# Rebalanced work across engines in the final normalisation of the down projection and in the per-pair Q/K preparation of the differential attention

A Trainium2 kernel in raw Bass, reviewed for correctness before it was run.

## The reference

~~~python
import math
import jax, jax.numpy as jnp
from jax import lax
import numpy as np
D_MODEL = 1024
BATCH = 1
SEQ = 1024
DEPTH = 1
MIX_WIDTH = D_MODEL
SGU_WIDTH = MIX_WIDTH // 2
SGU_GROUPS = 8
SGU_GROUP_DIM = SGU_WIDTH // SGU_GROUPS
CHUNK = 128
DIFF_WIDTH = MIX_WIDTH - SGU_WIDTH
DIFF_HEADS = 4
DIFF_HEAD_DIM = DIFF_WIDTH // (2 * DIFF_HEADS)
DIFF_V_DIM = 2 * DIFF_HEAD_DIM
Q_BLOCK = 128
REL_BUCKETS = 32
REL_MAX_DIST = 128
PEER_HEADS = 8
PEER_N_KEYS = 128
PEER_EXPERTS = PEER_N_KEYS * PEER_N_KEYS
PEER_TOPK = 16
PEER_KEY_DIM = 256
PEER_HALF = PEER_KEY_DIM // 2
PEER_TOKEN_BLOCK = 128
IN_COLS = 2 * SGU_WIDTH + 3 * DIFF_WIDTH
N_ADA = 6
EPS = 1e-6
kernel_name = "hybrid_sgu_diffattn_peer_block"
def rms_norm(x, g):
    xf = x.astype(jnp.float32)
    y = xf * lax.rsqrt(jnp.mean(xf * xf, axis=-1, keepdims=True) + EPS)
    return (y * g.astype(jnp.float32)).astype(x.dtype)
def layer_norm(x, g, b):
    xf = x.astype(jnp.float32)
    mu = jnp.mean(xf, axis=-1, keepdims=True)
    var = jnp.mean(jnp.square(xf - mu), axis=-1, keepdims=True)
    y = (xf - mu) * lax.rsqrt(var + EPS)
    return (y * g.astype(jnp.float32) + b.astype(jnp.float32)).astype(x.dtype)
def rel_bucket(dist):
    n = jnp.maximum(dist, 0)
    max_exact = REL_BUCKETS // 2
    nf = jnp.maximum(n, 1).astype(jnp.float32)
    large = max_exact + (jnp.log(nf / max_exact) / math.log(REL_MAX_DIST / max_exact)
                         * (REL_BUCKETS - max_exact)).astype(jnp.int32)
    large = jnp.minimum(large, REL_BUCKETS - 1)
    return jnp.where(n < max_exact, n, large)
def spatial_gating(u, v, ln_g, ln_b, w_s, b_s):
    B, S, _ = v.shape
    v = layer_norm(v, ln_g, ln_b)
    nc = S // CHUNK
    vc = v.reshape(B, nc, CHUNK, SGU_GROUPS, SGU_GROUP_DIM)
    w = w_s * jnp.tril(jnp.ones((CHUNK, CHUNK), w_s.dtype))
    mixed = jnp.einsum('gts,bcsgd->bctgd', w, vc) + b_s.T[None, None, :, :, None]
    return u * mixed.reshape(B, S, SGU_WIDTH)
def diff_attention(q, k, v, rel_bias, lam, subln_g, lam_init):
    B, S = q.shape[:2]
    nq = S // Q_BLOCK
    scale = DIFF_HEAD_DIM ** -0.5
    qb = q.reshape(B, nq, Q_BLOCK, DIFF_HEADS, 2, DIFF_HEAD_DIM).transpose(1, 0, 2, 3, 4, 5)
    k_pos = jnp.arange(S)
    def block(args):
        q_blk, i = args
        q_pos = i * Q_BLOCK + jnp.arange(Q_BLOCK)
        dist = q_pos[:, None] - k_pos[None, :]
        bias = rel_bias[rel_bucket(dist)].astype(jnp.float32)
        logits = jnp.einsum('bqhcd,bkhcd->bhcqk', q_blk, k).astype(jnp.float32) * scale
        logits = logits + bias.transpose(2, 0, 1)[None, :, None]
        logits = jnp.where((dist >= 0)[None, None, None], logits, -jnp.inf)
        p = jax.nn.softmax(logits, axis=-1)
        attn = p[:, :, 0] - lam * p[:, :, 1]
        return jnp.einsum('bhqk,bkhe->bqhe', attn.astype(v.dtype), v)
    out = lax.map(block, (qb, jnp.arange(nq)))
    out = out.transpose(1, 0, 2, 3, 4).reshape(B, S, DIFF_HEADS, DIFF_V_DIM)
    out = rms_norm(out, subln_g) * (1.0 - lam_init)
    return out.reshape(B, S, DIFF_HEADS * DIFF_V_DIM)
def peer(h, w_query, sub_keys, expert_u, expert_v):
    B, S, D = h.shape
    T = B * S
    hf = h.reshape(T, D)
    q = (hf @ w_query).reshape(T, PEER_HEADS, 2, PEER_HALF)
    scores = jnp.einsum('thcd,hcnd->thcn', q, sub_keys).astype(jnp.float32)
    s1, i1 = lax.top_k(scores[:, :, 0], PEER_TOPK)
    s2, i2 = lax.top_k(scores[:, :, 1], PEER_TOPK)
    cand_s = (s1[..., :, None] + s2[..., None, :]).reshape(T, PEER_HEADS, PEER_TOPK * PEER_TOPK)
    cand_i = (i1[..., :, None] * PEER_N_KEYS + i2[..., None, :]).reshape(T, PEER_HEADS, PEER_TOPK * PEER_TOPK)
    top_s, pos = lax.top_k(cand_s, PEER_TOPK)
    idx = jnp.take_along_axis(cand_i, pos, axis=-1)
    gates = jax.nn.softmax(top_s, axis=-1).astype(h.dtype)
    nb = T // PEER_TOKEN_BLOCK
    def block(args):
        x_b, idx_b, g_b = args
        u = expert_u[idx_b]
        act = jax.nn.gelu(jnp.einsum('thkd,td->thk', u, x_b))
        vv = expert_v[idx_b]
        return jnp.einsum('thk,thkd->td', g_b * act, vv)
    out = lax.map(block, (hf.reshape(nb, PEER_TOKEN_BLOCK, D),
                          idx.reshape(nb, PEER_TOKEN_BLOCK, PEER_HEADS, PEER_TOPK),
                          gates.reshape(nb, PEER_TOKEN_BLOCK, PEER_HEADS, PEER_TOPK)))
    return out.reshape(B, S, D)
def setup_inputs(seed: int = 0) -> dict:
    key = jax.random.key(seed)
    ks = jax.random.split(key, 20)
    f32 = jnp.float32
    D = D_MODEL
    nrm = lambda k, shape, s: jax.random.normal(k, shape, f32) * s
    return {
        "x": nrm(ks[0], (BATCH, SEQ, D), 1.0),
        "c": nrm(ks[1], (BATCH, D), 1.0),
        "w_ada": nrm(ks[2], (DEPTH, D, N_ADA * D), 0.5 * D ** -0.5),
        "b_ada": nrm(ks[3], (DEPTH, N_ADA * D), 0.01),
        "norm_g": 1.0 + nrm(ks[4], (DEPTH, 4, D), 0.05),
        "w_in": nrm(ks[5], (DEPTH, D, IN_COLS), D ** -0.5),
        "sgu_ln_g": 1.0 + nrm(ks[6], (DEPTH, SGU_WIDTH), 0.05),
        "sgu_ln_b": nrm(ks[7], (DEPTH, SGU_WIDTH), 0.01),
        "sgu_w": nrm(ks[8], (DEPTH, SGU_GROUPS, CHUNK, CHUNK), CHUNK ** -0.5),
        "sgu_b": 1.0 + nrm(ks[9], (DEPTH, SGU_GROUPS, CHUNK), 0.1),
        "diff_lambda": nrm(ks[10], (DEPTH, 4, DIFF_HEAD_DIM), 0.1),
        "diff_subln_g": 1.0 + nrm(ks[11], (DEPTH, DIFF_V_DIM), 0.05),
        "rel_bias": nrm(ks[12], (REL_BUCKETS, DIFF_HEADS), 0.5),
        "w_out": nrm(ks[13], (DEPTH, MIX_WIDTH, D), MIX_WIDTH ** -0.5),
        "peer_w_query": nrm(ks[14], (DEPTH, D, PEER_HEADS * PEER_KEY_DIM), D ** -0.5),
        "peer_sub_keys": nrm(ks[15], (DEPTH, PEER_HEADS, 2, PEER_N_KEYS, PEER_HALF), PEER_HALF ** -0.5),
        "peer_u": nrm(ks[16], (DEPTH, PEER_EXPERTS, D), D ** -0.5),
        "peer_v": nrm(ks[17], (DEPTH, PEER_EXPERTS, D), D ** -0.5),
    }
def reference(x, c, w_ada, b_ada, norm_g, w_in, sgu_ln_g, sgu_ln_b, sgu_w, sgu_b,
              diff_lambda, diff_subln_g, rel_bias, w_out, peer_w_query, peer_sub_keys,
              peer_u, peer_v):
    B, S, D = x.shape
    for l in range(DEPTH):
        mod = (jax.nn.silu(c) @ w_ada[l] + b_ada[l]).reshape(B, N_ADA, D)
        shift1, scale1, gate1, shift2, scale2, gate2 = [mod[:, i, None, :] for i in range(N_ADA)]
        h = rms_norm(x, norm_g[l, 0]) * (1.0 + scale1) + shift1
        z = h @ w_in[l]
        zs = jax.nn.gelu(z[..., :2 * SGU_WIDTH])
        a_out = spatial_gating(zs[..., :SGU_WIDTH], zs[..., SGU_WIDTH:],
                               sgu_ln_g[l], sgu_ln_b[l], sgu_w[l], sgu_b[l])
        zd = z[..., 2 * SGU_WIDTH:]
        q = zd[..., :DIFF_WIDTH].reshape(B, S, DIFF_HEADS, 2, DIFF_HEAD_DIM)
        k = zd[..., DIFF_WIDTH:2 * DIFF_WIDTH].reshape(B, S, DIFF_HEADS, 2, DIFF_HEAD_DIM)
        v = zd[..., 2 * DIFF_WIDTH:].reshape(B, S, DIFF_HEADS, DIFF_V_DIM)
        lam_init = 0.8 - 0.6 * math.exp(-0.3 * l)
        lp = diff_lambda[l].astype(jnp.float32)
        lam = jnp.exp(jnp.sum(lp[0] * lp[1])) - jnp.exp(jnp.sum(lp[2] * lp[3])) + lam_init
        b_out = diff_attention(q, k, v, rel_bias, lam, diff_subln_g[l], lam_init)
        y = jnp.concatenate([a_out, b_out], axis=-1) @ w_out[l]
        x = x + gate1 * rms_norm(y, norm_g[l, 1])
        h = rms_norm(x, norm_g[l, 2]) * (1.0 + scale2) + shift2
        y = peer(h, peer_w_query[l], peer_sub_keys[l], peer_u[l], peer_v[l])
        x = x + gate2 * rms_norm(y, norm_g[l, 3])
    return x
_drawn_inputs = setup_inputs
def setup_inputs(seed=0):
    import zlib
    import numpy as np
    out = dict(_drawn_inputs(seed))
    spreads = {}
    factors = {'sgu_ln_b': 5.417}
    for name, (base, spread) in spreads.items():
        noise = np.random.default_rng([zlib.crc32(name.encode()), seed]).standard_normal(out[name].shape)
        drawn = base * np.exp(spread * noise) if base else spread * noise
        out[name] = __import__('jax').numpy.asarray(drawn.astype(out[name].dtype))
    for name, factor in factors.items():
        out[name] = (out[name] * factor).astype(out[name].dtype)
    return out
~~~

## The kernel before

This version passed the check below.

Parts that the change does not touch are left out, as marked.

~~~python
import math
import concourse.bass as bass
from concourse import mybir
from contextlib import ExitStack
import numpy as np
F32 = mybir.dt.float32
F32R = mybir.dt.float32r
U32 = mybir.dt.uint32
I32 = mybir.dt.int32
ALU = mybir.AluOpType
ACT = mybir.ActivationFunctionType
AX = mybir.AxisListType
P = 128
D = 1024
DC = D // P
S = 1024
TT = S // P
HALF = 512
HEADS = 8
TOPK = 16
NKEY = 128
HC = 2 * HEADS
ETILES = NKEY
NQ = HC
LOWEST = -3.0e38
GT = 8
GBLK = 32
EPS = 1e-6
# ... lines 29 to 43 left out
def route_and_up(nc, h_hi, h_lo, stage, columns, ident, cols, keys_t, v_cols, v_in, a_in, scores, act_d, gate_d):
    with ExitStack() as ctx:
        sb = lambda n, s, d=F32: ctx.enter_context(nc.sbuf_tensor(n, s, d))
        sem = lambda n: ctx.enter_context(nc.semaphore(n))
# ... lines 48 to 79 left out
        ps_g = ctx.enter_context(nc.psum_tensor("ps_g", [P, GT, 2, NKEY], F32))
# ... lines 81 to 160 left out
        def _(act):
            def queries(u):
                for b in range(2):
                    n = 2 * u + b
                    if not isint(n) or n > 0:
                        act.wait_ge(raw_in[1 - b], 16 * (u + 1 + b))
                        act.wait_ge(up_done, n)
                        nc.scalar.activation(c_hi[:, 1 - b], raw[:, 1 - b], ACT.Copy).then_inc(hi_done, 1)
                    act.wait_ge(up_done, n + 1)
                    act.wait_ge(sc_mm, 2 * u)
                    nc.scalar.activation(res[:, b], ps_up[:, b], ACT.Copy).then_inc(res_done, 1)
                for c in range(2):
                    act.wait_ge(sc_mm, 2 * u + c + 1)
                    act.wait_ge(sc_stored[c], 16 * u)
                    act.wait_ge(head_read, u)
                    nc.scalar.activation(sc_out[:, c], ps_s[:, c], ACT.Copy).then_inc(sc_copied, 1)
            queries(0)
            with loop(nc, act, 1, HEADS) as u:
                queries(u)
            def gates_hi(s, v, q):
# ... lines 181 to 183 left out
                nc.scalar.activation(g_buf[:, :, GT * q:GT * q + GT], ps_g[:, :, 0].rearrange("p t n -> p n t"),
                                     ACT.Copy).then_inc(g_half, 1)
            def quarter(s, v):
                first, last = (isint(v) and v == i for i in (0, 3))
                for q in range(4):
# ... lines 189 to 192 left out
                    if not isint(n) or n + 1 <= last_n:
                        act.wait_ge(raw_in[1 - b], 16 * (k + NQ // 2 + 1 + b))
                        act.wait_ge(up_done, n)
                        nc.scalar.activation(c_hi[:, 1 - b], raw[:, 1 - b], ACT.Copy).then_inc(hi_done, 1)
                    if isint(v) and v == 0 and q == 0:
                        act.wait_ge(tile_routed, s + 1)
# ... lines 199 to 278 left out
        def _(pool):
# ... lines 280 to 282 left out
            def quarter(s, v):
                for q in range(4):
                    g = 16 * s + 4 * v + q
                    pool.wait_ge(eq_ready, g + 1)
                    for i, part in enumerate((gate_hi, gate_lo)):
                        t0 = GT * 4 * v + GT * q
                        col = part[:, bass.ds(t0, GT)].bitcast(F32).unsqueeze(2).to_broadcast([P, GT, NKEY])
                        nc.gpsimd.tensor_tensor(second_gate[:, q % 2, :, i], second_hot[:, q % 2], col, ALU.mult).then_inc(p_ready, 1)
            supersteps(pool, quarter)
        @block.vector
        def _(dve):
# ... lines 294 to 390 left out
            def gates_lo(g, q):
                dve.wait_ge(g_half, g + 1)
                out = g_buf[:, :, GT * q:GT * q + GT]
                nc.vector.tensor_tensor(out, ps_g[:, :, 1].rearrange("p t n -> p n t"), out, ALU.add).then_inc(g_copied, 1)
            def final_quarter(s, v):
                g = 16 * s + 4 * v
# ... lines 397 to 444 left out
                    if first and q == 3:
                        gates_lo(g - 1, 2)
                ch.reset()
            def token_tile(s):
                quarter(s, 0)
                with loop(nc, dve, 1, 4) as v:
                    quarter(s, v)
                dve.sem_inc(tile_routed, 1)
                gates_lo(16 * s + 15, 3)
            token_tile(0)
            with loop(nc, dve, 1, TT - 1) as s:
                token_tile(s)
            quarter(TT - 1, 0)
            with loop(nc, dve, 1, 3) as v:
                quarter(TT - 1, v)
            quarter(TT - 1, 3)
GROUP = 4
NGROUP = ETILES // GROUP
def down_and_finish(nc, stage, act_d, gate_d, v_cols, v_in, a_in, x_mid, gain, out):
    with ExitStack() as ctx:
        sb = lambda n, s, d=F32: ctx.enter_context(nc.sbuf_tensor(n, s, d))
        sem = lambda n: ctx.enter_context(nc.semaphore(n))
        a_raw = stage[:, 0:2 * S].rearrange("p (b t) -> p b t", b=2)
        v_raw = stage[:, 2 * D:4 * D].rearrange("p (b n) -> p b n", b=2)
        g_raw = sb("g_raw", [P, S // GBLK, GROUP, GBLK])
        v_hi = sb("v_hi", [P, 2, GROUP, D], F32R)
        v_lo = sb("v_lo", [P, 2, GROUP, D], F32R)
        c_hi = sb("coef_hi", [P, 2, GROUP, S], F32R)
        c_lo = sb("coef_lo", [P, 2, GROUP, S], F32R)
        acc = sb("acc", [P, TT, D])
        ss = sb("y_ss", [P, TT])
        rs = sb("y_rs", [P, TT])
        rr = sb("y_rr", [P, TT])
        eps = sb("y_eps", [P, 1])
        ps = ctx.enter_context(nc.psum_tensor("ps_y", [P, 4, 2, HALF], F32))
        g_in = sem("g_in")
        coef, coef_hi, coef_lo = sem("coef"), sem("coef_hi_done"), sem("coef_lo_done")
        vhi_done, vlo_done = sem("vhi_done"), sem("vlo_done")
        y_mm, y_added = sem("y_mm"), sem("y_added")
        eps_ready = sem("y_eps_ready")
        x_in = [sem("x_in0"), sem("x_in1")]
        sq_done, root_done, inv_done, out_ready = sem("sq_done"), sem("root_done"), sem("inv_done"), sem("out_ready")
        stored = sem("stored")
        dve_step = sem("dve_step_b")
        block = ctx.enter_context(nc.Block())
        @block.sync
        def _(sp):
            def gates_in(m):
                if not isinstance(m, int) or m > 0:
                    sp.wait_ge(coef, GROUP * m)
                src = gate_d[:, :, bass.ds(GROUP * m, GROUP), :].rearrange("b p j t -> p b (j t)")
                sp.dma_start(g_raw[:].rearrange("p b j t -> p b (j t)"), src).then_inc(g_in, 16)
            def load(m, j):
                e = GROUP * m + j
                b = j % 2
                if isinstance(m, int) and m == 0 and j < 2:
                    return
                sp.wait_ge(coef_lo, e - 1)
                sp.dma_start(a_raw[:, b], act_d[bass.ds(e, 1)].rearrange("o p t -> (o p) t")).then_inc(a_in[b], 16)
                sp.wait_ge(vlo_done, e - 1)
                sp.dma_start(v_raw[:, b], v_cols[bass.ds(e, 1)].rearrange("o p d -> (o p) d")).then_inc(v_in[b], 16)
            gates_in(0)
            for j in range(GROUP):
                load(0, j)
            with loop(nc, sp, 1, NGROUP) as m:
                gates_in(m)
                for j in range(GROUP):
                    load(m, j)
            sp.wait_ge(y_mm, TT * (NGROUP - 1))
            for t in range(TT):
                if t >= 2:
                    sp.wait_ge(out_ready, t - 1)
                else:
                    sp.wait_ge(coef_lo, ETILES)
                sp.dma_start(a_raw[:, t % 2], x_mid[t * P:t * P + P]).then_inc(x_in[t % 2], 16)
                if t >= 1:
                    sp.wait_ge(out_ready, t)
                    sp.dma_start(out[(t - 1) * P:t * P], acc[:, t - 1]).then_inc(stored, 16)
            sp.wait_ge(out_ready, TT)
            sp.dma_start(out[(TT - 1) * P:TT * P], acc[:, TT - 1]).then_inc(stored, 16)
            sp.wait_ge(stored, 16 * TT)
        @block.scalar
        def _(act):
            def split(m, p, j):
                b = j % 2
                act.wait_ge(v_in[b], 16 * (2 * m + j // 2 + 1))
                if not (isinstance(m, int) and m < 2):
                    act.wait_ge(y_mm, TT * (m - 1))
                nc.scalar.activation(v_hi[:, p, j], v_raw[:, b], ACT.Copy).then_inc(vhi_done, 1)
                act.wait_ge(coef, GROUP * m + j + 1)
                nc.scalar.activation(c_hi[:, p, j], a_raw[:, b], ACT.Copy).then_inc(coef_hi, 1)
            for m in range(2):
                for j in range(GROUP):
# ... lines 538 to 543 left out
            for t in range(TT):
                act.wait_ge(y_added, TT * (NGROUP - 1) + t + 1)
                if t >= 2:
                    act.wait_ge(sq_done, t - 1)
                nc.scalar.activation(v_raw[:, t % 2], acc[:, t], ACT.Square, accum_out=ss[:, t:t + 1]).then_inc(sq_done, 1)
                act.wait_ge(sq_done, t + 1)
                nc.scalar.activation(rs[:, t:t + 1], ss[:, t:t + 1], ACT.Sqrt, bias=eps[:], scale=1.0 / D).then_inc(root_done, 1)
        @block.tensor
        def _(pe):
# ... lines 553 to 559 left out
            def group(m, p, first=0):
                for t in range(first, TT):
                    pe.wait_ge(coef_lo, GROUP * m + GROUP)
                    pe.wait_ge(vlo_done, GROUP * m + GROUP)
                    pe.wait_ge(y_added, TT * m + t - 3)
                    for j in range(GROUP):
                        mm = products(t, p, j)
# ... lines 567 to 580 left out
        def _(dve):
            nc.vector.memset(eps[:], EPS).then_inc(eps_ready, 1)
            def product(m, p, j):
                b = j % 2
                e = GROUP * m + j
                if j == 0:
                    dve.wait_ge(g_in, 16 * (m + 1))
                dve.wait_ge(a_in[b], 16 * (2 * m + j // 2 + 1))
                a = a_raw[:, b].rearrange("p (k t) -> p k t", t=GBLK)
                nc.vector.tensor_tensor(a, a, g_raw[:, :, j], ALU.mult).then_inc(coef, 1)
                dve.wait_ge(vhi_done, e + 1)
                nc.vector.tensor_tensor(v_lo[:, p, j], v_raw[:, b], v_hi[:, p, j].bitcast(F32), ALU.subtract).then_inc(vlo_done, 1)
                dve.wait_ge(coef_hi, e + 1)
                nc.vector.tensor_tensor(c_lo[:, p, j], a_raw[:, b], c_hi[:, p, j].bitcast(F32), ALU.subtract).then_inc(coef_lo, 1)
            def add(m, t):
                total = ps[:, t % 4].rearrange("p a b -> p (a b)")
                dve.wait_ge(y_mm, TT * m + t + 1)
                if isinstance(m, int) and m == 0:
                    nc.vector.tensor_copy(acc[:, t], total).then_inc(y_added, 1)
                    return
                dve.wait_ge(y_added, TT * m - TT + t + 1)
                nc.vector.tensor_tensor(acc[:, t], total, acc[:, t], ALU.add).then_inc(y_added, 1)
            def step(m, p):
                for j in range(GROUP):
                    product(m + 1, 1 - p, j)
                    add(m, 2 * j)
                    add(m, 2 * j + 1)
            for j in range(GROUP):
                product(0, 0, j)
            step(0, 0)
            with loop(nc, dve, 0, NGROUP // 2 - 1) as w:
                step(2 * w + 1, 1)
                step(2 * w + 2, 0)
            for t in range(TT):
                add(NGROUP - 1, t)
                dve.wait_ge(root_done, t + 1)
                nc.vector.reciprocal(rr[:, t:t + 1], rs[:, t:t + 1]).then_inc(inv_done, 1)
                dve.wait_ge(inv_done, t + 1)
                nc.vector.scalar_tensor_tensor(out=acc[:, t], in0=acc[:, t], scalar=rr[:, t:t + 1], in1=gain[:],
                                               op0=ALU.mult, op1=ALU.mult).then_inc(dve_step, 1)
                dve.wait_ge(dve_step, t + 1)
                dve.wait_ge(x_in[t % 2], 16 * (t // 2 + 1))
                nc.vector.tensor_tensor(acc[:, t], acc[:, t], a_raw[:, t % 2], ALU.add).then_inc(out_ready, 1)
COLW = 256
HEADS_A = 4
DH = 64
VD = 128
NADA = 6
NW = 4
NL = 3
LAM_INIT = 0.8 - 0.6 * math.exp(-0.3 * 0)
RB = 32
RLEN = 3 * P - 1
SGU_G = 8
SW = 512
class Weights:
    def __init__(self, nc, ctx, w_in, stage):
        sb = lambda n, d=F32: ctx.enter_context(nc.sbuf_tensor(n, [P, 2, DC, COLW], d))
        sem = lambda n: ctx.enter_context(nc.semaphore(n))
        self.source = w_in
        self.raw = stage[:].rearrange("p (b k n) -> p b k n", b=2, k=DC)
        self.hi, self.lo = sb("wi_hi", F32R), sb("wi_lo", F32R)
        self.loaded = [sem("wi_in0"), sem("wi_in1")]
        self.hi_done, self.lo_done = sem("wi_hi_done"), sem("wi_lo_done")
    def load(self, sp, g):
        if g >= 2:
            sp.wait_ge(self.lo_done, g - 1)
        sp.dma_start(self.raw[:, g % 2], self.source[g]).then_inc(self.loaded[g % 2], 16)
    def split_hi(self, nc, act, g):
        act.wait_ge(self.loaded[g % 2], 16 * (g // 2 + 1))
        nc.scalar.activation(self.hi[:, g % 2], self.raw[:, g % 2], ACT.Copy).then_inc(self.hi_done, 1)
    def split_lo(self, nc, dve, g):
        dve.wait_ge(self.hi_done, g + 1)
        nc.vector.tensor_tensor(self.lo[:, g % 2], self.raw[:, g % 2], self.hi[:, g % 2].bitcast(F32), ALU.subtract).then_inc(self.lo_done, 1)
class Columns:
    def __init__(self, nc, ctx, stage):
        sem = lambda n: ctx.enter_context(nc.semaphore(n))
        self.raw = stage[:, 2 * D:4 * D].rearrange("p (b k n) -> p b k n", b=2, k=DC)
        self.hi, self.lo = (ctx.enter_context(nc.sbuf_tensor(n, [P, 2, DC, P], F32R)) for n in ("col_hi", "col_lo"))
        self.loaded = [sem("col_in0"), sem("col_in1")]
        self.hi_done, self.lo_done = sem("col_hi_done"), sem("col_lo_done")
        self.ps = ctx.enter_context(nc.psum_tensor("ps_up", [P, 2, 2, HALF], F32))
def modulate_and_norm(nc, x, c_col, w_ada, b_ada, g_col, ident, ones, c_silu, x_t, mod_cols, gain1, gain2, w, z_t, z_n):
    with ExitStack() as ctx:
        sb = lambda n, s, d=F32: ctx.enter_context(nc.sbuf_tensor(n, s, d))
        sems = []
        def sem(n):
            sems.append(ctx.enter_context(nc.semaphore("f1_" + n)))
# ... lines 669 to 680 left out
        ps_m = ctx.enter_context(nc.psum_tensor("ps_m", [P, 2, HALF], F32))
        ps_c = ctx.enter_context(nc.psum_tensor("ps_c", [P, DC, P], F32))
        ps_x = ctx.enter_context(nc.psum_tensor("ps_x", [P, 2, DC, P], F32))
# ... lines 684 to 703 left out
        def _(act):
# ... lines 705 to 709 left out
            def copy_turned(t):
                act.wait_ge(x_turned, t + 1)
                nc.scalar.activation(x_t[:, :, t * P:t * P + P], ps_x[:, t % 2], ACT.Copy).then_inc(x_copied, 1)
            for t in range(TT):
                act.wait_ge(x_ld[t], 16)
# ... lines 715 to 762 left out
        def _(dve):
# ... lines 764 to 767 left out
            def scale_rows(t):
                dve.wait_ge(rt_done, t + 1)
                nc.vector.reciprocal(inv[:, t:t + 1], root[:, t:t + 1]).then_inc(inv_done, 1)
                dve.wait_ge(inv_done, t + 1)
                nc.vector.tensor_scalar(xs[:, t], xs[:, t], inv[:, t:t + 1], None, ALU.mult).then_inc(scaled, 1)
            for i in range(2):
                for t in range(TT // 2 * i, TT // 2 * (i + 1)):
# ... lines 775 to 779 left out
                dve.wait_ge(b_in, 16)
                nc.vector.tensor_tensor(modb[i][:], ps_m[:].rearrange("p a b -> p (a b)"), bias[:, i], ALU.add).then_inc(mod_done, 1)
            dve.wait_ge(cols_mm, 2)
            dve.wait_ge(g_in, 16)
            nc.vector.scalar_tensor_tensor(out=mod_cols[:, 0], in0=ps_c[:, :, 0], scalar=1.0, in1=gcol[:, 0],
                                           op0=ALU.add, op1=ALU.mult).then_inc(cols_done, 1)
            w.split_lo(nc, dve, 0)
    return sems
def affine_cols(nc, dve, out, src, scale, shift, step, before):
    nc.vector.tensor_tensor(out, src, scale.unsqueeze(2).to_broadcast([P, DC, P]), ALU.mult).then_inc(step, 1)
    dve.wait_ge(step, before + 1)
    nc.vector.tensor_tensor(out, out, shift.unsqueeze(2).to_broadcast([P, DC, P]), ALU.add).then_inc(step, 1)
def in_project(nc, w, w_ada, b_ada, norm_g, g_col, ident, ones, c_silu, x_t, mod_cols, gain1, gain2, h_hi, h_lo, z_t, z_n, sgu_ln, spent):
    with ExitStack() as ctx:
        sb = lambda n, s, d=F32: ctx.enter_context(nc.sbuf_tensor(n, s, d))
        sem = lambda n: ctx.enter_context(nc.semaphore("f2_" + n))
        NG = 10
        ROWS = 4
# ... lines 798 to 804 left out
        ps = ctx.enter_context(nc.psum_tensor("ps_z", [P, 2, 2, HALF], F32))
        ps_m = ctx.enter_context(nc.psum_tensor("ps_m2", [P, 2, HALF], F32))
        ps_c = ctx.enter_context(nc.psum_tensor("ps_c2", [P, DC, P], F32))
# ... lines 808 to 857 left out
        def _(act):
            for k in range(DC):
                act.wait_ge(h_full, k + 1)
                nc.scalar.activation(h_hi[:, k], x_t[:, k], ACT.Copy).then_inc(h_hid, 1)
            w.split_hi(nc, act, 1)
            for g in range(NG):
                for j in range(2 if g < 6 else 4):
                    m = 2 * g + j if g < 6 else 12 + 4 * (g - 6) + j
                    act.wait_ge(mm_done, m + 1)
                    if g < 6:
                        func = ACT.Gelu_apprx_tanh if m < 4 else ACT.Copy
                        nc.scalar.activation(z_t[:, m], ps[:, j], func).then_inc(copied, 1)
                    else:
                        act.wait_ge(cols_mm, 2)
                        nc.scalar.activation(z_n[:, 2 * j:2 * j + 2, COLW * (g - 6):COLW * (g - 5)], ps[:, j % 2, :, 0:COLW],
                                             ACT.Gelu_apprx_tanh if g < 8 else ACT.Copy).then_inc(copied, 1)
                if g + 2 < NG:
                    act.wait_ge(used, g + 1)
# ... lines 876 to 941 left out
        def _(dve):
# ... lines 943 to 946 left out
            for k in range(DC):
                nc.vector.tensor_scalar(x_t[:, k], x_t[:, k], mod_cols[:, 0, k:k + 1], mod_cols[:, 1, k:k + 1],
                                        ALU.mult, ALU.add).then_inc(h_full, 1)
                if k:
                    h_lo_part(k - 1)
            h_lo_part(DC - 1)
            w.split_lo(nc, dve, 1)
            def row(r):
                dst = part[r % 2]
                for k in range(DC):
                    n = DC * r + k
                    dve.wait_ge(w_ld[n % NW], 16 * (n // NW + 1))
                    if k == 0:
                        if r >= 2:
                            dve.wait_ge(mod_mm, r - 1)
                        nc.vector.tensor_scalar(dst, chunk[n % NW], c_silu[:, 0:1], None, ALU.mult).then_inc(sliced, 1)
                    else:
                        dve.wait_ge(sliced, n)
                        nc.vector.scalar_tensor_tensor(out=dst, in0=chunk[n % NW], scalar=c_silu[:, k:k + 1], in1=dst,
                                                       op0=ALU.mult, op1=ALU.add).then_inc(sliced, 1)
            def finish(r):
                dve.wait_ge(mod_mm, r + 1)
                dve.wait_ge(bias_in, 16 * (r + 1) if r < 2 else 16 * ROWS)
                gain = (gain1, gain2)[r][:] if r < 2 else bias_at[r]
                nc.vector.tensor_tensor(gain, ps_m[:].rearrange("p a b -> p (a b)"), bias_at[r], ALU.add).then_inc(summed, 1)
                if r < 2:
                    dve.wait_ge(summed, r + 1)
                    dve.wait_ge(gain_in, 16 * (r + 1))
                    nc.vector.tensor_tensor(gain, gain, norm_gain, ALU.mult).then_inc(mod_done, 1)
                else:
                    dve.wait_ge(summed, r + 1)
# ... lines 978 to 989 left out
            nc.vector.scalar_tensor_tensor(out=mod_cols[:, 2], in0=ps_c[:, :, 0], scalar=1.0, in1=gcol[:, 2],
                                           op0=ALU.add, op1=ALU.mult).then_inc(cols_done, 1)
            w.split_lo(nc, dve, 8)
            w.split_lo(nc, dve, 9)
# ... lines 994 to 1013 left out
def mix(nc, z_t, z_n, stage, sgu_wt, sgu_b, lam_p, subln_col, rel_bias, bucket_hot, tbl_d, ident, cat_hi, cat_lo, w_out, wo_ld):
    with ExitStack() as ctx:
        sb = lambda n, s, d=F32: ctx.enter_context(nc.sbuf_tensor(n, s, d))
        sem = lambda n: ctx.enter_context(nc.semaphore("mx_" + n))
# ... lines 1018 to 1045 left out
        ps_l = ctx.enter_context(nc.psum_tensor("ps_l", [P, 4, HALF], F32))
        ps_t = ctx.enter_context(nc.psum_tensor("ps_t", [P, TT, P], F32))
        ps_o = ctx.enter_context(nc.psum_tensor("ps_o", [P, 2, HALF], F32))
# ... lines 1049 to 1060 left out
        PAIR = 2 * TT
        rising = list(range(1, TT, 2))
        ORDER = [(a, i) for i in rising + [i - 1 for i in rising[::-1]] for a in range(2)]
        FAR = [0]
# ... lines 1065 to 1095 left out
        def _(act):
            for h in range(HEADS_A):
                act.wait_ge(tb_mm, HEADS_A)
                nc.scalar.activation(logit_row[:, h * HALF:h * HALF + RLEN], ps_row[:, h * HALF:h * HALF + RLEN],
                                     ACT.Copy).then_inc(tb_copied, 1)
            act.wait_ge(ready, 2)
            nc.scalar.activation(lame[:], lamd[:], ACT.Exp).then_inc(lam_exp, 1)
            for c in range(TT):
                act.wait_ge(mix_u, c + 1)
                nc.scalar.activation(cat_hi[:, 0:4, c * P:c * P + P], att[:, c % 2, 0:SW].rearrange("p (g t) -> p g t", g=4),
                                     ACT.Copy).then_inc(sgu_hi, 1)
            def far_part(w, m):
                i = ORDER[m][1]
                if i < 2:
                    return
                n = (i - 1) * P
                act.wait_ge(l_done, PAIR * w + m + 1)
                if m >= NL:
                    act.wait_ge(comb_done, PAIR * w + m - NL + 1)
                nc.scalar.activation(logit[:, m % NL, :, 0:n], ps_far[:, :, 0:n], ACT.Identity,
                                     bias=far_pair[:, ORDER[m][0]:ORDER[m][0] + 1]).then_inc(far_done, 1)
            def exps(w, m):
                n = (ORDER[m][1] + 1) * P
                act.wait_ge(max_done, PAIR * w + m + 1)
                for c in range(2):
                    nc.scalar.activation(logit[:, m % NL, c, 0:n], logit[:, m % NL, c, 0:n], ACT.Exp, bias=nmax[:, m % 2, c:c + 1],
                                         accum_out=ssum[:, m % 2, c:c + 1]).then_inc(exp_done, 1)
            def copy_t(w, m):
                n = ORDER[m][1] + 1
                act.wait_ge(t_done, PAIR * w + m + 1)
                if m >= 2:
                    act.wait_ge(o_mm, PAIR * w + m - 1)
                nc.scalar.activation(att_t[:, m % 2, 0:n], ps_t[:, 0:n], ACT.Copy).then_inc(t_copied, 1)
            def squares(w, m):
                i = ORDER[m][1]
                act.wait_ge(o_done, PAIR * w + m + 1)
                if m:
                    act.wait_ge(sq_sum, PAIR * w + m)
                col = 2 * w + ORDER[m][0]
                nc.scalar.activation(sq_row[:], o_all[:, i, bass.ds(col * VD, VD)], ACT.Square,
                                     accum_out=osq[:, i, bass.ds(col, 1)]).then_inc(sq_sum, 1)
            with loop(nc, act, 0, HEADS_A // 2) as w:
                act.wait_ge(pair_free, w + 1)
                far_part(w, 0)
                far_part(w, 1)
                exps(w, 0)
                for m in range(PAIR):
                    if m + 1 < PAIR:
                        exps(w, m + 1)
                    if m + 2 < PAIR:
                        far_part(w, m + 2)
                    copy_t(w, m)
                    if m >= 1:
                        squares(w, m - 1)
                squares(w, PAIR - 1)
                act.wait_ge(sq_sum, PAIR * w + PAIR)
            nc.scalar.activation(ort[:], osq[:], ACT.Sqrt, bias=eps[:], scale=1.0 / VD).then_inc(o_root, 1)
            for t in range(TT):
                act.wait_ge(ot_mm, t + 1)
                nc.scalar.activation(cat_hi[:, 4:8, t * P:t * P + P], ps_l[:, t % 2, 0:SW].rearrange("p (g t) -> p g t", g=4),
                                     ACT.Copy, scale=sgs[:]).then_inc(o_hi, 1)
        @block.tensor
        def _(pe):
            pe.wait_ge(ready, 4)
            for h in range(HEADS_A):
                mm = pe.matmul(ps_row[:, h * HALF:h * HALF + RLEN], rbb[:, h], hot[:], start=True, stop=True)
            mm.then_inc(tb_mm, HEADS_A)
            pe.wait_ge(tb_copied, HEADS_A)
            pe.wait_ge(masked, 1)
            for c in range(TT):
                if c >= 2:
                    pe.wait_ge(mix_b, c - 1)
                for g in range(SGU_G):
                    r = g % 2 * DH
# ... lines 1170 to 1172 left out
            def logits(w, m):
                g = PAIR * w + m
                hh, i = ORDER[m]
                if m == 0:
                    pe.wait_ge(pair_ready, 3 * w + 3)
                if m:
                    pe.wait_ge(near_done, g)
# ... lines 1180 to 1230 left out
        def _(dve):
# ... lines 1232 to 1236 left out
            ch.sync()
            nc.vector.tensor_reduce(lamd[:], lamw[:], AX.X, ALU.add).then_inc(ready, 1)
            nc.vector.tensor_scalar(sgs[:], sg[:], 1.0 - LAM_INIT, None, ALU.mult).then_inc(ready, 1)
            dve.wait_ge(lam_exp, 1)
            ch.done(nc.vector.scalar_tensor_tensor(out=neglam[:], in0=lame[:, 1:2], scalar=-LAM_INIT, in1=lame[:, 0:1],
# ... lines 1242 to 1245 left out
            def mixed(c):
                a = att[:, c % 2, 0:SW].rearrange("p (g t) -> p g t", g=4)
                dve.wait_ge(mix_mm, c + 1)
                if c >= 2:
                    dve.wait_ge(sgu_lo, c - 1)
                nc.vector.tensor_tensor(a, ps_l[:, c % 2, 0:SW].rearrange("p (g t) -> p g t", g=4), bt[:], ALU.add).then_inc(mix_b, 1)
                dve.wait_ge(mix_b, c + 1)
                nc.vector.tensor_tensor(a, a, z_t[:, 0:4, c * P:c * P + P], ALU.mult).then_inc(mix_u, 1)
            def mixed_lo(c):
                a = att[:, c % 2, 0:SW].rearrange("p (g t) -> p g t", g=4)
# ... lines 1256 to 1267 left out
            def near(w, m):
# ... lines 1269 to 1273 left out
                bias = tb[:, bass.ds(2 * w + ORDER[m][0], 1), 2 * P - width:2 * P].to_broadcast([P, 2, width])
                nc.vector.tensor_tensor(logit[:, m % NL, :, k0:k0 + width], ps_near[:, :, 0:width], bias, ALU.add).then_inc(near_done, 1)
            def maximum(w, m):
                g = PAIR * w + m
                n = (ORDER[m][1] + 1) * P
                dve.wait_ge(near_done, g + 1)
                if FAR[m + 1]:
                    dve.wait_ge(far_done, FAR[PAIR] * w + FAR[m + 1])
                ch.done(nc.vector.tensor_reduce(mx[:, m % 2], logit[:, m % NL, :, 0:n], AX.X, ALU.max))
                ch.sync()
                nc.vector.tensor_scalar(nmax[:, m % 2], mx[:, m % 2], -1.0, None, ALU.mult).then_inc(max_done, 1)
            def combine(w, m):
                g = PAIR * w + m
                n = (ORDER[m][1] + 1) * P
                b = m % 2
                dve.wait_ge(exp_done, 2 * g + 2)
                if m >= 2:
                    dve.wait_ge(o_done, PAIR * w + m - 1)
                ch.done(nc.vector.reciprocal(sinv[:, b], ssum[:, b]))
                ch.sync()
                ch.done(nc.vector.scalar_tensor_tensor(out=fac[:, b:b + 1], in0=ssum[:, b, 0:1], scalar=neglam[:], in1=sinv[:, b, 1:2],
                                                       op0=ALU.mult, op1=ALU.mult))
                ch.sync()
                if m >= 2:
                    dve.wait_ge(t_done, PAIR * w + m - 1)
                nc.vector.scalar_tensor_tensor(out=att[:, b, 0:n], in0=logit[:, m % NL, 1, 0:n], scalar=fac[:, b:b + 1],
                                               in1=logit[:, m % NL, 0, 0:n], op0=ALU.mult, op1=ALU.add).then_inc(comb_done, 1)
            def output(w, m):
                dve.wait_ge(o_mm, PAIR * w + m + 1)
                col = (2 * w + ORDER[m][0]) * VD
                nc.vector.tensor_scalar(o_all[:, ORDER[m][1], bass.ds(col, VD)], ps_o[:, m % 2, 0:VD], sinv[:, m % 2, 0:1], None,
                                        ALU.mult).then_inc(o_done, 1)
            ch.reset()
            dve.sem_inc(pair_free, 1)
            with loop(nc, dve, 0, HEADS_A // 2) as w:
                nc.vector.tensor_scalar(pair_qk[:, 0:2], z_t[:, bass.ds(4 + 2 * w, 2)], DH ** -0.5, None, ALU.mult).then_inc(pair_ready, 1)
                nc.vector.tensor_copy(pair_qk[:, 2:4], z_t[:, bass.ds(8 + 2 * w, 2)]).then_inc(pair_ready, 1)
                nc.vector.tensor_copy(far_pair[:], far[:, bass.ds(2 * w, 2)]).then_inc(pair_ready, 1)
                for m in range(2):
                    near(w, m)
                    maximum(w, m)
                for m in range(PAIR):
                    combine(w, m)
                    if m + 2 < PAIR:
                        near(w, m + 2)
                        maximum(w, m + 2)
                    if m >= 1:
                        output(w, m - 1)
                output(w, PAIR - 1)
                dve.wait_ge(o_done, PAIR * w + PAIR)
                dve.sem_inc(pair_free, 1)
                ch.reset()
            dve.wait_ge(o_root, 1)
            nc.vector.reciprocal(oin[:], ort[:]).then_inc(o_inv, 1)
            dve.wait_ge(o_inv, 1)
            def normed(t):
                o = o_all[:, t].rearrange("p (h n) -> p h n", h=HEADS_A)
                nc.vector.tensor_tensor(o, o, oin[:, t].unsqueeze(2).to_broadcast([P, HEADS_A, VD]), ALU.mult).then_inc(o_ready, 1)
            normed(0)
            normed(1)
            for t in range(TT):
                if t + 2 < TT:
                    normed(t + 2)
                dve.wait_ge(o_hi, t + 1)
                nc.vector.scalar_tensor_tensor(out=cat_lo[:, 4:8, t * P:t * P + P],
                                               in0=ps_l[:, t % 2, 0:SW].rearrange("p (g t) -> p g t", g=4), scalar=sgs[:],
                                               in1=cat_hi[:, 4:8, t * P:t * P + P].bitcast(F32),
                                               op0=ALU.mult, op1=ALU.subtract).then_inc(o_lo, 1)
def out_project_and_norm(nc, x, w_out, h_hi, h_lo, mod_cols, gain1, ident, stage, wo_ld, cols, columns, x_mid):
    with ExitStack() as ctx:
        sb = lambda n, s, d=F32: ctx.enter_context(nc.sbuf_tensor(n, s, d))
        sem = lambda n: ctx.enter_context(nc.semaphore("op_" + n))
# ... lines 1346 to 1358 left out
        ps_x = ctx.enter_context(nc.psum_tensor("ps_xo", [P, 2, DC, P], F32))
# ... lines 1360 to 1385 left out
        def _(act):
            for k in range(DC):
                act.wait_ge(wo_ld[k % 2], 16 * (k // 2 + 1))
                nc.scalar.activation(w_hi[:, k], raw[:, k % 2], ACT.Copy).then_inc(w_hid, 1)
            act.wait_ge(ready, 1)
            def y_root(t):
# ... lines 1392 to 1404 left out
            def hi(t):
                act.wait_ge(hf_done, 2 * t + 2)
                nc.scalar.activation(h_hi[:, :, t * P:t * P + P], hf[:, t % 2], ACT.Copy).then_inc(hi_done, 1)
            for t in range(TT):
                y_root(t)
# ... lines 1410 to 1412 left out
                if t == 3:
                    for n in range(2):
                        act.wait_ge(columns.loaded[n], 16)
                        nc.scalar.activation(columns.hi[:, n], columns.raw[:, n], ACT.Copy).then_inc(columns.hi_done, 1)
            hi(TT - 1)
        @block.tensor
# ... lines 1419 to 1456 left out
        def _(dve):
# ... lines 1458 to 1461 left out
            def residual(t):
# ... lines 1463 to 1470 left out
                nc.vector.scalar_tensor_tensor(out=xm[:, b], in0=ps_y[:, b].rearrange("p a b -> p (a b)"), scalar=iny[:, t:t + 1],
                                               in1=gain1[:], op0=ALU.mult, op1=ALU.mult).then_inc(y_gain, 1)
                dve.wait_ge(y_gain, t + 1)
                dve.wait_ge(x_ld[b], 16 * (t // 2 + 1))
                nc.vector.tensor_tensor(xm[:, b], xm[:, b], xt[:, b], ALU.add).then_inc(x_new, 1)
            def scaled(t):
                b = t % 2
# ... lines 1478 to 1480 left out
                if t >= 2:
                    dve.wait_ge(xt_done, t - 1)
                nc.vector.tensor_scalar(xr[:, b], xm[:, b], inx[:, t:t + 1], None, ALU.mult).then_inc(xr_done, 1)
            def modulated(t):
                dve.wait_ge(xt_done, t + 1)
# ... lines 1486 to 1503 left out
def layout(d):
    L = {}
# ... lines 1506 to 1533 left out
def build(nc, t, scratch="Internal"):
    dram = lambda n, s: nc.dram_tensor(n, s, F32, kind=scratch).ap()
# ... lines 1536 to 1540 left out
    with ExitStack() as ctx:
        sb = lambda n, s, d=F32: ctx.enter_context(nc.sbuf_tensor(n, s, d))
        v_in = [ctx.enter_context(nc.semaphore(n)) for n in ("v_in0", "v_in1")]
        a_in = [ctx.enter_context(nc.semaphore(n)) for n in ("a_in0", "a_in1")]
        gain2 = sb("gain2", [P, D])
        stage = sb("stage", [P, 4 * D])
        with ExitStack() as inner:
            sb = lambda n, s, d=F32: inner.enter_context(nc.sbuf_tensor(n, s, d))
# ... lines 1549 to 1553 left out
            wo_ld = [inner.enter_context(nc.semaphore(n)) for n in ("w_out_in0", "w_out_in1")]
            with nc.sbuf_tensor("z_t", [P, 12, S], F32) as z_t, nc.sbuf_tensor("z_n", [P, TT, 2 * SW], F32) as z_n:
                with ExitStack() as first:
                    ones, c_silu = (first.enter_context(nc.sbuf_tensor(n, s, F32)) for n, s in (("ones_f", [P, P]), ("c_silu", [P, DC])))
# ... lines 1558 to 1569 left out
def kernel(**inputs):
# ... lines 1571 to 1574 left out
    t = {k: nc.dram_tensor(k, v.shape, mybir.dt.from_np(v.dtype), kind="ExternalInput").ap() for k, v in arrays.items()}
    t["out"] = nc.dram_tensor("out", (S, D), F32, kind="ExternalOutput").ap()
# ... lines 1577 to 1580 left out
~~~

## The change

The last stage multiplies each finished token tile by its gain while the Scalar engine is still computing the sum of squares and the root. One fused instruction then applies the reciprocal root and adds the residual, so less Vector work follows the root. In the attention, the copy of the key rows for each pair of heads moves from the Vector engine to the Scalar engine. The Scalar engine is free at that point, so the two halves of `pair_qk` are prepared in parallel.

~~~diff
--- before.py
+++ after.py
@@ -471,8 +471,9 @@
         v_lo = sb("v_lo", [P, 2, GROUP, D], F32R)
         c_hi = sb("coef_hi", [P, 2, GROUP, S], F32R)
         c_lo = sb("coef_lo", [P, 2, GROUP, S], F32R)
         acc = sb("acc", [P, TT, D])
+        gained = sb("y_gained", [P, 2, D])
         ss = sb("y_ss", [P, TT])
         rs = sb("y_rs", [P, TT])
         rr = sb("y_rr", [P, TT])
         eps = sb("y_eps", [P, 1])
@@ -612,16 +613,19 @@
                 step(2 * w + 1, 1)
                 step(2 * w + 2, 0)
             for t in range(TT):
                 add(NGROUP - 1, t)
+                dve.wait_ge(y_added, TT * (NGROUP - 1) + t + 1)
+                if t >= 2:
+                    dve.wait_ge(out_ready, t - 1)
+                nc.vector.tensor_tensor(gained[:, t % 2], acc[:, t], gain[:], ALU.mult).then_inc(dve_step, 1)
                 dve.wait_ge(root_done, t + 1)
                 nc.vector.reciprocal(rr[:, t:t + 1], rs[:, t:t + 1]).then_inc(inv_done, 1)
                 dve.wait_ge(inv_done, t + 1)
-                nc.vector.scalar_tensor_tensor(out=acc[:, t], in0=acc[:, t], scalar=rr[:, t:t + 1], in1=gain[:],
-                                               op0=ALU.mult, op1=ALU.mult).then_inc(dve_step, 1)
                 dve.wait_ge(dve_step, t + 1)
                 dve.wait_ge(x_in[t % 2], 16 * (t // 2 + 1))
-                nc.vector.tensor_tensor(acc[:, t], acc[:, t], a_raw[:, t % 2], ALU.add).then_inc(out_ready, 1)
+                nc.vector.scalar_tensor_tensor(out=acc[:, t], in0=gained[:, t % 2], scalar=rr[:, t:t + 1], in1=a_raw[:, t % 2],
+                                               op0=ALU.mult, op1=ALU.add).then_inc(out_ready, 1)
 COLW = 256
 HEADS_A = 4
 DH = 64
 VD = 128
@@ -1135,8 +1139,9 @@
                 nc.scalar.activation(sq_row[:], o_all[:, i, bass.ds(col * VD, VD)], ACT.Square,
                                      accum_out=osq[:, i, bass.ds(col, 1)]).then_inc(sq_sum, 1)
             with loop(nc, act, 0, HEADS_A // 2) as w:
                 act.wait_ge(pair_free, w + 1)
+                nc.scalar.activation(pair_qk[:, 2:4], z_t[:, bass.ds(8 + 2 * w, 2)], ACT.Copy).then_inc(pair_ready, 1)
                 far_part(w, 0)
                 far_part(w, 1)
                 exps(w, 0)
                 for m in range(PAIR):
@@ -1306,9 +1311,8 @@
             ch.reset()
             dve.sem_inc(pair_free, 1)
             with loop(nc, dve, 0, HEADS_A // 2) as w:
                 nc.vector.tensor_scalar(pair_qk[:, 0:2], z_t[:, bass.ds(4 + 2 * w, 2)], DH ** -0.5, None, ALU.mult).then_inc(pair_ready, 1)
-                nc.vector.tensor_copy(pair_qk[:, 2:4], z_t[:, bass.ds(8 + 2 * w, 2)]).then_inc(pair_ready, 1)
                 nc.vector.tensor_copy(far_pair[:], far[:, bass.ds(2 * w, 2)]).then_inc(pair_ready, 1)
                 for m in range(2):
                     near(w, m)
                     maximum(w, m)
~~~

## The check

The check is the build for the chip, then a run in the instruction-level simulator with its race detector on. The run must end, and the outputs must be finite and agree with the reference within bounds. The ways it can end:

A. it passes
B. a data race: two accesses to the same memory (SBUF, PSUM or DRAM) that nothing orders, a PSUM bank conflict among them
C. a semaphore race: a wait that different increments can meet, or an increment or clear that is not ordered with a wait and can change what the wait sees
D. deadlock or hang: instructions wait on each other for ever, whether the build finds the cycle, the simulator stops, or the run times out
E. NaN or inf turns up in an output or on the way
F. wrong values: finite, but they differ from the reference by more than the check allows
G. a read of memory that was never written or still holds another tile's data, or an access out of bounds
H. the build refuses the kernel: no space, an operand or instruction that the hardware rules do not allow, or a check of the builder such as low-precision accumulation
I. the chip stops the program with an error

## The review, before the run

**Space.** `gained` is `[P, 2, D]` in float32, 8 KiB per partition.
- Before the change, `gain2` 4 + `stage` 16 + `g_raw` 16 + four split buffers of 32 + `acc` 32 made 196 KiB. It is now 204 KiB plus about 100 bytes for `ss`, `rs`, `rr` and `eps`.
- The Trainium skill's SBUF page gives about 208 KiB usable, so roughly 4 KiB remains. The `inner` buffers cannot be live here: `h_hi` and `h_lo` alone would have broken the old version.

**`gained`.** The Vector engine is its only writer and reader.
- Write to read: `dve.wait_ge(dve_step, t + 1)` stands before the fused instruction, and `dve_step` rises once per tile.
- Reuse: tile t overwrites the half read at t-2. That read raised `out_ready` to t-1, and `dve.wait_ge(out_ready, t - 1)` precedes the write. At t=2 it waits for 1, already issued by the same engine, so it cannot block.

**`acc[:, t]`.**
- The gain product reads it after `dve.wait_ge(y_added, TT * (NGROUP - 1) + t + 1)`, so the last add has landed.
- The fused instruction overwrites it. The Scalar `Square` read finishes before `root_done` reaches t+1, because that engine waits `sq_done` first. The Vector engine waits `root_done` before the reciprocal. The gain read is closed by `dve_step`.
- The output store waits `out_ready` t+1 for tile t, as before.

**`a_raw` as residual.** `x_in[t % 2]` is awaited at `16 * (t // 2 + 1)`. The refill for t+2 waits `out_ready` t+1, raised by the instruction that reads the slot. The sync queue needs only `out_ready` t-1 to issue load t, so no cycle forms. `rr` is closed by `inv_done`.

**`pair_ready` counts.** Per trip, the Vector engine gives two (scaled Q, `far_pair`) and the Scalar engine one. `pe.wait_ge(pair_ready, 3 * w + 3)` therefore needs all three: 3 at w=0 and 6 at w=1.
- An increment from trip 1 must not stand in for one from trip 0. The Vector trip 1 starts after `dve.wait_ge(o_done, PAIR * w + PAIR)`, that is 16 outputs, which follow the PE wait. The Scalar trip 1 starts after `pair_free` reaches 2, raised after that same wait. Neither can run ahead.

**`pair_qk[:, 2:4]` reuse.** The Scalar engine now writes bytes that PE read in the previous trip. `act.wait_ge(pair_free, w + 1)` stands directly before the copy. The last logits lead through combine, transpose and `o_mm` to `o_done` 16, then to `dve.sem_inc(pair_free, 1)`. That increment comes from the sequencer, but the wait before it is on completed instructions, so the chain holds.

**`far_pair`.** Scalar reads it in `far_part` only after `l_done`, which follows the PE wait for all three increments.

**Deadlock.** The Scalar copy is issued before any wait on `l_done` or `max_done` in the trip, so PE can always obtain its third increment. The initial `pair_free` increment precedes the Vector loop.

**Source and shape.** `z_t[:, 8:12]` was written in the earlier block. The visible code of the mix stage only reads `z_t`. At w=1 the slice is 10:12 of 12 rows. Scalar already uses loop-valued slices (`o_all` in `squares`). An `ACT.Copy` from SBUF to SBUF is legal and touches no PSUM bank.

**Numerics.** `(acc*rr)*gain + x` becomes `(acc*gain)*rr + x`, a difference of rounding only. The key copy changes engine but not value or destination dtype.

**Least trusted place.** `pair_ready` now receives unordered increments from two engines, and the allocation of `pair_qk` is not shown. The wait equals the full total, so no subset can meet it. If the buffer aliases something earlier in the stage, the first `pair_free` increment still follows every wait the Vector engine made before its own old copy.

Chances: A 87, B 4, C 3, D 1, E 0.5, F 1.5, G 0.5, H 2, I 0.5.

Forecast: A

## The result

The version passed the check.

## Which parts matter

Each of these was run through the same check:

- the change without its part at lines 616 to 616 (from `dve.wait_ge(root_done, t + 1)`) of the kernel before: deadlocked ("DeadlockException: Deadlock detected! / simulate(): machine quiescent with 43 timeline(s) still parked — deadlock: /   core 0 I-10157: parked on DeviceAcquire { device: Engine { engine: PE, component: WAIT_STAGE }, role: OTHER, parts: DeviceParts { mask: 65535, mode: 0 } }")
- the change without its part at lines 619 to 623 (from `nc.vector.scalar_tensor_tensor(out=acc[:, t], in0=acc[:, t], scalar=rr`) of the kernel before: failed with a data race ("RaceCondition: Single-core race (core 0) / READ(acc) without proper synchronization with prior op WRITE(acc) which is DVE instruction #3159, but this READ is only synchronized with DVE instructions through #3158. / Prior Instruction I-10542 : DVE TensorScalarPtr wait:S[inv_done]>=1 out=[dt.float32@acc_set:[[8192, 128], [1, 1024]]] in=[dt.float32@acc_set:[[8192, 128], [1, 1024]], dt.float32@y_rr_set:[[8, 128], [1, 1]], dt.float32@gain2_set:[[1024, 128], [1, 1024]]] op0=AluOpType.mult reverse0=False op1=AluOpType.mult reverse1=False apply_transpose=False i")
- the change without its part at lines 1139 to 1139 (from `far_part(w, 0)`) of the kernel before: deadlocked ("DeadlockException: Deadlock detected! / simulate(): machine quiescent with 13 timeline(s) still parked — deadlock: /   core 0 I-10663: parked on DeviceAcquire { device: Engine { engine: PE, component: WAIT_STAGE }, role: OTHER, parts: DeviceParts { mask: 65535, mode: 0 } }")

## Why

The change removes a producer from one place and supplies it in another, twice. Each time the count stays equal to what the waiter asks for.

**`dve_step` in the tail of `down_and_finish`.**
- In code order, each tile now issues the product into `gained`, which raises `dve_step` once. It then runs the reciprocal, waits `dve.wait_ge(dve_step, t + 1)`, and only then issues the fused instruction.
- Without the inserted product and its two waits the run deadlocked. In the code shown, nothing else raises `dve_step` any more, so the Vector engine stops at tile 0.
- The message prints a parked PE instruction and no semaphore. That fits: tile 0's `add` leaves `y_added` at `TT * (NGROUP - 1) + 1`, while `pe.wait_ge(y_added, TT * m + t - 3)` needs one more at t=5.

**One increment per tile, from the right instruction.**
- Leaving out the replacement at lines 619 to 623 keeps the product and the old multiply, and both raise `dve_step`.
- The product alone then meets the wait for 1. The old multiply writes `acc`, and a later read is covered only "through #3158" while the write is #3159. The printed `inv_done` value of 1 places this in tile 0.
- By the code, that read is the old residual add. Program order on the Vector engine did not count as ordering.

**Reading `acc[:, t]` early.**
- The old multiply came after `root_done`, which already implied the finished `add`. The product now runs before that wait, so it needs its own `dve.wait_ge(y_added, TT * (NGROUP - 1) + t + 1)`.
- Dropping it would leave a read directly behind a write on one engine, the kind of gap the run above reported. Not run.
- The final write to `acc[:, t]` still follows `root_done`, so the `Square` read is finished.

**Reuse of `gained`.**
- The line `dve.wait_ge(out_ready, t - 1)` covers the read of tile t-2.
- The `y_added` wait just above it is on an instruction issued after that read. If the detector credits everything up to a counted instruction, as "through #3158" suggests, the `out_ready` wait adds no ordering. Not run.

**`pair_ready` in the mix stage.**
- The Vector engine now gives two increments per trip and the Scalar engine one, against `pe.wait_ge(pair_ready, 3 * w + 3)`.
- Without the Scalar copy the run deadlocked with PE parked, which fits two increments against three at w=0. The message does not name the semaphore.
- Keeping the Vector copy as well would give four increments and two writers of `pair_qk[:, 2:4]`. Not run.

**Position of the Scalar copy.**
- It stands after `act.wait_ge(pair_free, w + 1)`. For the second trip, that value comes after `dve.wait_ge(o_done, PAIR * w + PAIR)`, so PE has finished with the old keys. By the code, the last `squares` call of the first trip has already made the Scalar engine wait for `o_done` at the same count, so the `pair_free` wait is not the sole source of that order. Moving the copy above the wait was not run.
- It also stands before `exps(w, 0)`, whose `max_done` needs logits from PE. The first two `far_part` calls have i=1 and return at once, so they do not matter here.

**Space and numerics.** The build accepted the extra 8 KiB per partition, and the regrouped product stayed within the bounds.

The evidence does not settle whether each added wait is necessary, since no single wait was removed alone.

## On a chip

A simulator pass does not show whether the new split saves time. The Trainium skill's VectorE and ScalarE pages give Vector fp32 SBUF copies a two-element mode and Scalar one element per cycle, so the moved copy may itself be slower; no timing is shown. Whether rounding on a chip stays within the same bounds rests on nothing shown.

## The review in hindsight

The forecast was right. Two counts decided it: `dve_step` "rises once per tile" before its wait, and `pair_ready` gets two increments from one engine and one from the other against `3 * w + 3`. The runs with a part left out bear on these counts: removing a producer deadlocked both times, and a doubled `dve_step` gave a race.

The review also went past the totals. It argued that an increment from the second trip cannot stand in for one from the first, using the `o_done` and `pair_free` waits. The space sum of 204 KiB against about 208 is consistent with the build accepting the kernel.

It credited the reuse of `gained` to the `out_ready` wait, which is right. If the detector credits everything up to a counted instruction, the `y_added` wait above it covers the same read as well; no run tested this.

## What to carry to other kernels

When an instruction that raises a semaphore is moved or replaced, recount every increment against the wait. One too few deadlocked here, and one too many let the wait be met by the wrong instruction and produced a race. When a read is moved ahead of a wait, ask what else that wait was ordering. The race above and the Trainium skill's VectorE page both show that program order on the Vector engine does not make a read after a write safe.
